# A change to a kernel

A Trainium2 kernel in Tile. Each change is traced through the code before it is run; then its result is given, and at the end why.

## The inputs

From the reference program:

~~~python
D_MODEL = 1024
BATCH = 1
SEQ = 256
DEPTH = 2
D_NSA = 512
D_LRU = 512
D_CONV = 512
D_MIX = D_NSA + D_LRU + D_CONV
HEAD_DIM = 64
N_HEADS = D_NSA // HEAD_DIM
N_KV = 2
N_REP = N_HEADS // N_KV
KV_W = N_KV * HEAD_DIM
L_CMP = 32
S_CMP = 16
CMP_HIDDEN = 256
L_SLC = 64
K_SEL = 16
WINDOW = 512
Q_BLOCK = 128
N_BRANCH = 3
ROPE_THETA = 10000.0
LRU_BLOCKS = 8
LRU_BLOCK_W = D_LRU // LRU_BLOCKS
LRU_CONV = 4
LRU_C = 8.0
CONV_K = 31
EPS = 1e-6
NEG = -1e30
FORCE = 1e4
COL_SIZES = (D_NSA, KV_W, KV_W, KV_W, KV_W, KV_W, KV_W, N_HEADS * N_BRANCH,
             D_NSA, D_LRU, D_LRU, D_CONV, D_CONV, D_CONV)
N_IN = D_NSA * 2 + KV_W * 6 + N_HEADS * N_BRANCH + D_LRU * 2 + D_CONV * 3
DEPTH_2 = 1
GRID_W = 64
CTX_LEN = 256
N_MOD = 6
MLA_HEADS = 4
MLA_Q_RANK = 256
MLA_KV_RANK = 128
MLA_NOPE = 128
MLA_ROPE = 64
MLA_V = 128
MLA_QK = MLA_NOPE + MLA_ROPE
ROPE_AXIS = MLA_ROPE // 2
ROPE_BASE = 10000.0
ML_HEADS = 4
ML_QK = 64
ML_V = 128
ML_CHUNK = 64
CONV_W = 3
PEER_HEADS = 8
def setup_inputs(seed=0):
    out = dict(first_inputs(seed))
    for name, value in second_inputs(seed + 1).items():
        if name != "x":
            out[name + "_2"] = value
    return out
def setup_inputs(seed=0):
    import zlib
    import numpy as np
    out = dict(_drawn_inputs(seed))
    spreads = {}
    factors = {'norm_g': 3.872,
     'b_gate': 8.0,
     'cmp_pos': 8.0,
     'lru_b_a': 8.0,
     'lru_b_i': 8.0,
     'conv_dw_b': 3.957,
     'conv_ln_g': 6.725,
     'conv_ln_b': 7.409,
     'final_g': 2.676,
     'b_ada_2': 5.685,
     'g_norm1_2': 8.0,
     'g_cq_2': 8.0,
     'g_ckv_2': 8.0,
     'g_qn_2': 8.0,
     'g_kn_2': 8.0,
     'b_igate_2': 64.0,
     'g_mlstm_2': 64.0,
     'g_norm2_2': 29.051}
    for name, (base, spread) in spreads.items():
        noise = np.random.default_rng([zlib.crc32(name.encode()), seed]).standard_normal(out[name].shape)
        drawn = base * np.exp(spread * noise) if base else spread * noise
        out[name] = __import__('jax').numpy.asarray(drawn.astype(out[name].dtype))
    for name, factor in factors.items():
        out[name] = (out[name] * factor).astype(out[name].dtype)
    return out
~~~

## The kernel

This version passes the check below. Parts that the changes do not touch are left out, as marked.

~~~python
import numpy as np
import concourse.bacc as bacc
import concourse.bass as bass
import concourse.tile as tile
from concourse import mybir
from concourse.bass_utils import run_bass_kernel_spmd
F32 = mybir.dt.float32
F32R = mybir.dt.float32r
BF = mybir.dt.bfloat16
F16 = mybir.dt.float16
I32 = mybir.dt.int32
U32 = mybir.dt.uint32
AF = mybir.ActivationFunctionType
ALU = mybir.AluOpType
AX = mybir.AxisListType
PSUM = bass.MemoryType.PSUM
T = 256
D = 1024
EPS = 1e-6
NEG = -1e30
MAGIC = 1597463007.0
QC, KCC, VCC, KSC, VSC, KWC, VWC, GC, ZNC, UC, ZLC, GAC, GBC, ZCC = (
# ... lines 23 to 31 left out
_o = 0
for _n, _w in (("fg", 8), ("g1", 8), ("g2", 8), ("gcq", 2), ("gckv", 1), ("gqn", 1), ("gqr", 1),
               ("gkn", 1), ("gkr", 1), ("cqk", 12), ("bada", 48), ("c", 16)):
    PB2[_n] = (_o, _o + _w)
    _o += _w
NPB2 = _o
CN = {}
# ... lines 39 to 44 left out
NCN = _o
def _ktile(w, n):
    k, m = w.shape
    return w.reshape(k // 128, 128, m // n, n).transpose(2, 1, 0, 3)
def _pk(w):
    return w.reshape(w.shape[0] // 128, 128, w.shape[1]).transpose(1, 0, 2)
def _vec(v):
    return v.reshape(-1, 128).T
def constants():
    c = np.zeros((128, NCN), np.float32)
    def put(name, v):
        a, b = CN[name]
        c[:, a:b] = v
# ... lines 58 to 62 left out
    def perm(blk):
        m = np.zeros((128, 128))
        half = blk // 2
        for b in range(0, 128, blk):
            for i in range(half):
                m[b + half + i, b + i] = -1.0
                m[b + i, b + half + i] = 1.0
        return m
# ... lines 71 to 87 left out
        tt = b * 128 + p
# ... lines 89 to 95 left out
HP = [g * 4 + j for j in range(4) for g in range(2)]
def pack(inp):
# ... lines 98 to 105 left out
    tiles = []
# ... lines 107 to 121 left out
    rows = np.concatenate([hc, 512 + ar(1024)])
    wo = f["w_out"][:, rows]
    o["woa"] = np.stack([_ktile(wo[l][:1024], 128) for l in range(2)])
    o["wob"] = np.stack([_ktile(wo[l][1024:], 256) for l in range(2)])
    o["pw2"] = np.stack([_pk(f["conv_w_pw2"][l]) for l in range(2)])
    o["cw1"] = np.stack([np.stack([_pk(f["cmp_w1"][l, a]) for a in range(2)]) for l in range(2)])
    w2 = np.stack([np.stack([_pk(f["cmp_w2"][l, a]) for a in range(2)]) for l in range(2)])
# ... lines 129 to 136 left out
    def put(l, name, v):
        a, b = PB1[name]
        pb[l, :, a:b] = v
# ... lines 140 to 153 left out
    def put2(name, v):
        a, b = PB2[name]
        pb2[:, a:b] = v
    put2("fg", _vec(f["final_g"]))
    put2("g1", _vec(f["g_norm1_2"][0]))
    put2("g2", _vec(f["g_norm2_2"][0]))
# ... lines 160 to 163 left out
        put2(nm + "n", g[:128, None])
        put2(nm + "r", np.concatenate([g[128:], g[128:]])[:, None])
    put2("cqk", f["conv_qk_2"][0].T.reshape(4, 128, 3).transpose(1, 0, 2).reshape(128, 12))
    put2("bada", _vec(f["b_ada_2"][0]))
    put2("c", np.stack([_vec(f["c_2"][0]), _vec(f["c_ctx_2"])], axis=-1).reshape(128, 16))
    o["pb2"] = pb2
    wi = f["w_in_2"][0]
    kr = 384 + ar(64)
    gc2 = 1984 + ar(16)
    t2 = [ar(128), 128 + ar(128), 256 + ar(128)] + [448 + i * 128 + ar(128) for i in range(4)]
    w2 = np.zeros((8, 128, 8, 128), np.float32)
    w2[:7] = _ktile(wi[:, np.concatenate(t2)], 128)
    w2[7, :, :, 0:80] = _pk(wi[:, np.concatenate([kr, gc2])])
    o["w2t"] = w2
    o["w2v"] = _pk(wi[:, 960:1472])
    o["w2o"] = _pk(wi[:, 1472:1984])
    o["bif"] = np.concatenate([f["b_igate_2"][0].reshape(-1), f["b_fgate_2"][0].reshape(-1)])[None]
    o["gml"] = f["g_mlstm_2"]
    uq = f["w_uq_2"][0]
    uc = [h * 192 + ar(128) for h in range(4)]
    uc += [np.concatenate([h * 192 + 128 + ar(64) for h in (2 * r, 2 * r + 1)]) for r in range(2)]
    o["wuq"] = _pk(uq[:, np.concatenate(uc)])
    ukv = f["w_ukv_2"][0]
    kc = [h * 256 + ar(128) for h in range(4)] + [h * 256 + 128 + ar(128) for h in range(4)]
    o["wukv"] = ukv[:, np.concatenate(kc)]
    o["wo2"] = _ktile(f["w_out_2"][0], 128)
    o["wada"] = f["w_ada_2"][0].reshape(8, 128, 6, 4, 256).transpose(2, 0, 1, 3, 4)
    o["wpq"] = _ktile(f["w_pq_2"][0], 128)
    o["subk"] = f["sub_keys_2"][0].reshape(16, 128, 128).transpose(2, 0, 1)
    u = f["expert_u_2"][0]
    o["eu"] = u.reshape(128, 128, 8, 128).transpose(0, 3, 2, 1)
    o["ev"] = f["expert_v_2"][0].reshape(128, 128, 1024)
    return {k: np.ascontiguousarray(v) for k, v in o.items()}
P = dict(glu=10, kv=31, kk=36, q=41, cmp=46, cmpd=5, w1n=52, cv0=35, cvd=35, att=65, attd=5,
         mix=130, woa=135, ln=145, pw2=160, wob=165, mod=5, m1=5, m2=5, sp=25, L0=10, L1=200, S=380, B=500, rt=2, g0=-20, ga=80, gb=150, gc=130)
def program(tc, A, dbg=lambda *a: None, stop=99):
    nc = tc.nc
    act, dve, pe, pool = nc.scalar, nc.vector, nc.tensor, nc.gpsimd
    cnt = [0]
    def at(us):
        tc.cur_priority = 1000 + int(us * 1000)
    def mk(p, shape, dt=F32, tag=None, bufs=None):
        cnt[0] += 1
        kw = {} if bufs is None else {"bufs": bufs}
        return p.tile(list(shape), dt, name=f"{tag}_{cnt[0]}", tag=tag, **kw)
    def mm(out, lhsT, rhs, start, stop):
        pe.matmul(out, lhsT, rhs, start=start, stop=stop)
    def tr(out, in_, ident):
        pe.transpose(out, in_, ident)
    def stt(out, a, s, b, op0, op1, e=None):
        (e or dve).scalar_tensor_tensor(out, a, s, b, op0=op0, op1=op1)
    def ts(out, a, s1, s2, op0, op1=ALU.bypass, e=None):
        (e or dve).tensor_scalar(out, a, s1, s2, op0=op0, op1=op1)
    def tt(out, a, b, op, e=None):
        (e or dve).tensor_tensor(out, a, b, op=op)
    mul, add, sub = ALU.mult, ALU.add, ALU.subtract
    at(0)
    cp = tc.alloc_tile_pool(name="cp", bufs=1)
    wp = tc.alloc_tile_pool(name="wp", bufs=1)
    XT = mk(cp, [128, 8, T], tag="XT")
    for k in range(0, 8, 2):
        nc.sync.dma_start(XT[:, k:k + 2], A["xT"][:, k:k + 2])
    cst = mk(cp, [128, NCN], tag="cst")
    nc.sync.dma_start(cst[:, 0:256], A["const"][:, 0:256])
    def C(name):
        a, b = CN[name]
        return cst[:, a:b]
    ident, ones = C("ident"), C("ones")
    pb1 = [mk(cp, [128, NPB1], tag=f"pb1{l}") for l in range(2)]
# ... lines 233 to 237 left out
    def P1(l, name):
        a, b = PB1[name]
        return pb1[l][:, a:b]
    def P2(name):
        a, b = PB2[name]
        return pb2[:, a:b]
# ... lines 244 to 247 left out
    LOAD_LEAD, SPLIT_LEAD = 25000, 6000
    NRAW, NSP, NWA, NWM = 5, 3, 2, 2
    def wload(src, shape, tag="w", bufs=NRAW, pl=wp):
        p = tc.cur_priority
        tc.cur_priority = max(p - LOAD_LEAD, 2000)
        w = mk(pl, shape, tag=tag, bufs=bufs)
        nc.sync.dma_start(w, src)
        tc.cur_priority = p
        return w
    def wsplit(src, shape, tag="w"):
        w = wload(src, shape, tag)
        p = tc.cur_priority
        tc.cur_priority = max(p - SPLIT_LEAD, 0)
        hi = mk(wp, shape, F32R, tag=tag + "h", bufs=NSP)
        act.activation(hi, w, AF.Copy)
        lo = mk(wp, shape, F32R, tag=tag + "l", bufs=NSP)
        tt(lo, w, hi.bitcast(F32), sub)
        tc.cur_priority = p
        return hi, lo
    def mm3(out, pairs, first=True, last=True):
        n = len(pairs)
        for i, (ah, al, bh, bl) in enumerate(pairs):
            mm(out, ah, bh, first and i == 0, False)
            mm(out, ah, bl, False, False)
            mm(out, al, bh, False, last and i == n - 1)
    def rsqrt(p, v, shape, tag, bufs=2):
        y = mk(p, shape, I32, tag=tag + "y", bufs=bufs)
        ts(y, v.bitcast(I32), -0.5, MAGIC, mul, add)
        y = y.bitcast(F32)
        hv = mk(p, shape, tag=tag + "h", bufs=bufs)
        ts(hv, v, -0.5, None, mul)
        t = mk(p, shape, tag=tag + "t", bufs=bufs)
        for _ in range(3):
            tt(t, y, y, mul)
            tt(t, t, hv, mul)
            stt(y, t, 1.5, y, add, mul)
        return y
    ps = tc.alloc_tile_pool(name="ps", bufs=2, space=PSUM)
    PB = dict(acc=3, s=2, t=2, c=1)
    def psum(tag, shape):
        return mk(ps, shape, tag=tag, bufs=PB[tag])
    def total(p, srcs, square, scales=None):
# ... lines 290 to 307 left out
        return r[0:32 * c], 32 * c
    def token_sums(p, srcs, scales=None):
        r, c = total(p, srcs, True, scales)
        acc = psum("s", [128, 2])
        for b in range(2):
            mm(acc[:, b:b + 1], r[:, b * 128:b * 128 + 128], ones[0:c, 0:1], True, True)
        return acc
    def spread(p, y):
        bc = psum("t", [128, T])
        for b in range(2):
            dg = mk(p, [128, 128], tag="dg", bufs=2)
            ts(dg, ident, y[:, b:b + 1], None, mul)
            mm(bc[:, b * 128:b * 128 + 128], ones, dg, True, True)
        return bc
    def norm_rstd(p, srcs, dim, eps=EPS):
        acc = token_sums(p, srcs)
        v = mk(p, [128, 2], tag="nv", bufs=2)
        ts(v, acc, 1.0 / (32 * dim), eps, mul, add)
        return spread(p, rsqrt(p, v, [128, 2], "n"))
    hh = mk(cp, [128, 8, T], F32R, tag="hh")
    hl = mk(cp, [128, 8, T], F32R, tag="hl")
    def norm_apply(p, src, gain, shift=None, hi=hh, lo=hl, bc=None):
        if bc is None:
            bc = norm_rstd(p, [src[:, k] for k in range(8)], D)
        for k in range(0, 8, 2):
            t = mk(p, [128, 2, T], tag="tmp2", bufs=2)
            for q in range(2):
                stt(t[:, q], src[:, k + q], gain[:, k + q:k + q + 1], bc, mul, mul)
            if shift is None:
                act.activation(hi[:, k:k + 2], t, AF.Copy)
                tt(lo[:, k:k + 2], t, hi[:, k:k + 2].bitcast(F32), sub)
            else:
                for q in range(k, k + 2):
                    act.activation(hi[:, q], t[:, q - k], AF.Identity, bias=shift[:, q:q + 1])
                    stt(lo[:, q], t[:, q - k], shift[:, q:q + 1], hi[:, q].bitcast(F32), add, sub)
    b1 = tc.alloc_tile_pool(name="b1", bufs=1)
    lo64, hi64, full = slice(0, 64), slice(64, 128), slice(0, 128)
    def slot(tag, n, dt=F32, bufs=1):
        return mk(b1, [128, SLOTS[tag]], dt, tag=tag, bufs=bufs)[:, 0:n]
    SLOTS = dict(g1=2048, g2=2048, g3=2048, g4=2048, g5=2048, g6=2048, gz4=1024, cz=1024, lu=2180, cs=512, silc=258,
# ... lines 348 to 371 left out
    def tables():
# ... lines 373 to 378 left out
        BIG = 12582912.0
        HALFPI = 1.5707963267948966
        PI_IN = 3.1415925
        for dst, q in ((sinT, 0.0), (cosT, 0.25)):
            n = mk(b1, [128, T], tag="tmp", bufs=3)
            ts(n, ang, 1.0 / (2 * np.pi), q, mul, add)
            ts(n, n, BIG, BIG, add, sub)
            r = mk(b1, [128, T], tag="tmp", bufs=3)
            stt(r, n, -C1, ang, mul, add)
            stt(r, n, -C2, r, mul, add)
            stt(r, n, -C3, r, mul, add)
            if q:
                ts(r, r, HALFPI, None, add)
            ts(r, r, PI_IN, -PI_IN, ALU.min, ALU.max)
            act.activation(dst, r, AF.Sin)
    lrc, hba, hbi, dwb2, hlb = [], [], [], [], []
    def small_params():
        ab = mk(b1, [128, 2, 4], tag="spa")
        for l in range(2):
            act.activation(ab[:, l], P1(l, "lam"), AF.Abs)
        act.activation(ab, ab, AF.Exp, scale=-1.0)
        act.activation(ab, ab, AF.Ln, bias=1.0)
        for l in range(2):
            rl = mk(b1, [128, 4], tag="spr", bufs=2)
            ts(rl, P1(l, "lam"), -1.0, 0.0, mul, ALU.max)
            c = mk(b1, [128, 4], tag=f"lrc{l}")
            tt(c, ab[:, l], rl, add)
            ts(c, c, -4.0, None, mul)
            nm = mk(b1, [128, 4], tag=f"lrn{l}")
            ts(nm, c, -1.0, None, mul)
            lrc.append((c, nm))
            for lst, name, w in ((hba, "ba", 4), (hbi, "bi", 4), (hlb, "lnb", 4)):
                h = mk(b1, [128, w], tag=f"h{name}{l}")
                ts(h, P1(l, name), 0.5, None, mul)
                lst.append(h)
            h = mk(b1, [128, 4], tag=f"dwb{l}")
            ts(h, P1(l, "dwb"), 2.0, None, mul)
            dwb2.append(h)
    def layer(l, L):
        at(L)
        norm_apply(b1, XT, P1(l, "ng"))
        if l == 0:
            at(L + P["sp"])
            small_params()
            tables()
        def proj2(i, t=None):
            acc = psum("acc", [128, 2, T])
            for q in range(2):
                if t is not None:
                    at(L + t + 2.6 * q)
                wh, wl = wsplit(A["w1"][l, i + q], [128, 8, 128])
                mm3(acc[:, q], [(wh[:, k], wl[:, k], hh[:, k], hl[:, k]) for k in range(8)])
            if t is not None:
                at(L + t + 5.2)
            return acc
        def rope(acc, n, outs):
            u = mk(b1, [128, 2, T], tag="tmp2", bufs=2)
            act.activation(u[:, 0:n], acc[:, 0:n], AF.Copy)
            rot = psum("s", [128, 2, T])
            mm(rot[:, 0:n], C("perm1"), u[:, 0:n], True, True)
            t2 = mk(b1, [128, 2, T], tag="tmp2b", bufs=2)
            tt(t2[:, 0:n], rot[:, 0:n], sinT[:, None, :].broadcast_to([128, n, T]), mul)
            tt(u[:, 0:n], u[:, 0:n], cosT[:, None, :].broadcast_to([128, n, T]), mul)
            for dst, sl in outs:
                tt(dst, u[sl, 0:n], t2[sl, 0:n], add)
        for i in (0, 2):
            gb = proj2(2 * i, P["glu"] + 5.2 * i)
            th = mk(b1, [128, 2, T], tag="tmp2", bufs=2)
            act.activation(th, gb, AF.Tanh, scale=0.5)
            ga = proj2(2 * i + 2, P["glu"] + 5.2 + 5.2 * i)
            stt(uc[:, i:i + 2, 30:], th, 1.0, ga, add, mul)
        g5 = slot("g5", 2048).rearrange("p (w n) -> p w n", w=2)
        cv = g5[:, 0].rearrange("p (i t) -> p i t", i=4)
# ... lines 452 to 515 left out
        for i, (k0, k1) in enumerate(((0, 3), (3, 6), (6, 8))):
            at(L + P["w1n"] + 3.7 * i)
            wnh, wnl = wsplit(A["w1n"][l, :, k0:k1], [128, k1 - k0, 280])
            for b in range(2):
                bs = slice(b * 128, b * 128 + 128)
                mm3(nacc[b], [(hh[:, k, bs], hl[:, k, bs], wnh[:, k - k0], wnl[:, k - k0]) for k in range(k0, k1)],
                    k0 == 0, k1 == 8)
        bgb = mk(b1, [128, 24], tag="bgb", bufs=2)
# ... lines 524 to 543 left out
        def lru_in(i):
            u = proj2(8 + i)
            act.activation(ul[:, i:i + 2, 3:], u, AF.Copy)
        def lru_gates(i):
            act.activation(xc[:, i], ul[:, i, 0:T], AF.Identity, scale=lcw[:, i * 4:i * 4 + 1], bias=lcb[:, i:i + 1])
            for j in range(1, 4):
                stt(xc[:, i], ul[:, i, j:j + T], lcw[:, i * 4 + j:i * 4 + j + 1], xc[:, i], mul, add)
            rp = psum("s", [128, 2, T])
            for w in range(2):
                mm(rp[:, w], wai[:, w, i], xc[:, i], True, True)
            act.activation(tha[:, i], rp[:, 0], AF.Tanh, scale=0.5, bias=hba[l][:, i:i + 1])
            act.activation(thi[:, i], rp[:, 1], AF.Tanh, scale=0.5, bias=hbi[l][:, i:i + 1])
# ... lines 556 to 572 left out
        def zpair(i):
            acc = proj2(20 + i)
            th = mk(b1, [128, 2, T], tag="tmp2", bufs=2)
            act.activation(th, acc, AF.Tanh, scale=0.5)
            stt(gz[:, i:i + 2] if i < 8 else gzc[:, i - 8:i - 6], th, 1.0, acc, add, mul)
        onat = []
        def attend(b):
# ... lines 580 to 586 left out
            for bi in (1, 2):
                ops = psum("t", [128, 512])
                step = 2 - b
                for jj in range(0, 4, step):
# ... lines 591 to 595 left out
                    nh = 2 * step
                    s2 = sps.rearrange("p a g k -> p (a g) k")
                    mx = mk(b1, [128, 4], tag="mxs", bufs=4)
                    dve.tensor_reduce(mx[:, 0:nh], s2, axis=AX.X, op=ALU.max)
                    ts(mx[:, 0:nh], mx[:, 0:nh], -0.125, None, mul)
                    pr = mk(b1, [128, nh, nk], tag="pr", bufs=3)
                    for i in range(nh):
                        act.activation(pr[:, i], s2[:, i], AF.Exp, bias=mx[:, i:i + 1], scale=0.125,
                                       accum_out=sums[:, bi, 2 * jj + i:2 * jj + i + 1])
                    yield
                    pT = psum("acc", [128, 4, 128])
                    for i in range(nh):
# ... lines 608 to 638 left out
            dve.tensor_reduce(sums[:, 0], pc[b][:, :, 0:15], axis=AX.X, op=add)
            yield
            pct = psum("acc", [128, 2, 128])
            for i in range(2):
# ... lines 643 to 653 left out
            tt(ow, ocp.rearrange("p a (h d) -> p (a h) d", d=64), gsb[:, :, None].broadcast_to([128, 8, 64]), mul)
            tt(o8, o8, ow, add)
        other = [lambda: lru_in(0), lambda: lru_in(2), lambda: lru_gates(0), lambda: zpair(4), lambda: lru_gates(1),
                 lambda: zpair(6), lambda: lru_gates(2), lambda: zpair(8), lambda: lru_gates(3), lambda: zpair(10),
                 lru_scan, lambda: zpair(0), lambda: zpair(2)]
        n = 0
        for b in range(2):
            for _ in attend(b):
                at(L + P["att"] + P["attd"] * n)
                if n > 0 and other:
                    other.pop(0)()
                n += 1
        for f in other:
            f()
        g6 = slot("g6", 2048, F32R).rearrange("p (w i t) -> p w i t", w=2, i=4)
        mch, mcl = g6[:, 0], g6[:, 1]
        def pick(i):
            return (hh, hl, i) if i < 8 else (mch, mcl, i - 8)
        def msplit(i, src):
            h, lo, j = pick(i)
            act.activation(h[:, j:j + 2], src, AF.Copy)
            tt(lo[:, j:j + 2], src, h[:, j:j + 2].bitcast(F32), sub)
        at(L + P["mix"])
        for i in (0, 2):
            tt(gz[:, 4 + i:6 + i], xc[:, i:i + 2], gz[:, 4 + i:6 + i], mul)
            msplit(4 + i, gz[:, 4 + i:6 + i])
        for b in range(2):
            bs = slice(b * 128, b * 128 + 128)
            yps = psum("t", [128, 4, 128])
            for j in range(4):
                tr(yps[:, j], onat[b][:, j * 128:(j + 1) * 128], ident)
            tt(gz[:, 0:4, bs], yps, gz[:, 0:4, bs], mul)
        for i in (0, 2):
            msplit(i, gz[:, i:i + 2])
        for n in range(0, 8, 2):
            acc = psum("acc", [128, 2, T])
            for q in range(2):
                at(L + P["woa"] + 2.6 * (n + q))
                wh, wl = wsplit(A["woa"][l, n + q], [128, 8, 128])
                mm3(acc[:, q], [(wh[:, k], wl[:, k], hh[:, k], hl[:, k]) for k in (4, 5, 6, 7, 0, 1, 2, 3)])
            stt(XT[:, n:n + 2], acc, 0.5, XT[:, n:n + 2], mul, add)
        at(L + P["ln"])
        r, _ = total(b1, [cv[:, k] for k in range(4)], False)
        mu = psum("s", [128, T])
        mm(mu, ones, r, True, True)
        for i in range(4):
            stt(cv[:, i], mu, -1.0 / (32 * 512), cv[:, i], mul, add)
        bc = norm_rstd(b1, [cv[:, k] for k in range(4)], 512, 4 * EPS)
        pw = [wload(A["pw2"][l, :, k:k + 2], [128, 2, 512], "wa", NWA, b1) for k in (0, 2)]
        for i in range(4):
            stt(cv[:, i], cv[:, i], P1(l, "lng")[:, i:i + 1], bc, mul, mul)
            th = mk(b1, [128, T], tag="tmp", bufs=3)
            act.activation(th, cv[:, i], AF.Tanh, scale=0.5, bias=hlb[l][:, i:i + 1])
            ts(cv[:, i], cv[:, i], P1(l, "lnb")[:, i:i + 1], None, add)
            stt(cv[:, i], th, 1.0, cv[:, i], add, mul)
        at(L + P["pw2"])
        for n in (0, 2):
            acc = psum("acc", [128, 2, T])
            for q in range(2):
                for k in range(4):
                    mm(acc[:, q], pw[k // 2][:, k % 2, (n + q) * 128:(n + q + 1) * 128], cv[:, k], k == 0, k == 3)
            stt(gzc[:, n:n + 2], acc, 0.5, gzc[:, n:n + 2], mul, mul)
            msplit(8 + n, gzc[:, n:n + 2])
        for n2 in range(4):
            at(L + P["wob"] + 2.6 * n2)
            wh, wl = wsplit(A["wob"][l, n2], [128, 4, 256])
            acc = psum("acc", [128, 2, T])
            for q in range(2):
                s = slice(q * 128, q * 128 + 128)
                mm3(acc[:, q], [(wh[:, k, s], wl[:, k, s], mch[:, k], mcl[:, k]) for k in range(4)])
            stt(XT[:, n2 * 2:n2 * 2 + 2], acc, 0.5, XT[:, n2 * 2:n2 * 2 + 2], mul, add)
    modt = mk(cp, [128, 48, 2], tag="modt")
    mg = {}
    def modulation():
        sc = slot("silc", 256).rearrange("p (k w) -> p k w", k=8)
        def prep():
            nc.sync.dma_start(pb2, A["pb2"])
            cT = P2("c").rearrange("p (k w) -> p k w", w=2)
            pool.memset(sc, 0.0)
            s2 = sc[:, :, 0:2]
            act.activation(s2, cT, AF.Tanh, scale=0.5)
            stt(s2, s2, 1.0, cT, add, mul)
            ts(s2, s2, 0.5, None, mul)
        def part(m):
            acc = psum("c", [128, 256])
            for k in range(8):
                w = wload(A["wada"][m, k], [128, 4, 256], "wm", NWM, b1)
                for j in range(4):
                    pe.matmul(acc[32 * j:32 * j + 32], sc[:, k], w[:, j], start=k == 0, stop=k == 7,
                              tile_position=(0, 32 * j))
            rows = slot("rows", 256)
            act.activation(rows, acc, AF.Copy)
            tp = psum("c", [128, 2, 128])
            for q in range(2):
                tr(tp[:, q], rows[:, q * 128:q * 128 + 128], ident)
            src = tp.rearrange("p q (j w) -> p j q w", w=32)[:, :, :, 0:2]
            tt(modt[:, m * 8:m * 8 + 8].rearrange("p (j q) w -> p j q w", q=2), src,
               P2("bada")[:, m * 8:m * 8 + 8].rearrange("p (j q) -> p j q", q=2)[:, :, :, None].broadcast_to([128, 4, 2, 2]), add)
            for nm, m_, w, g in (("lat", 1, 0, "g1"), ("ctx", 1, 1, "g1"), ("pr", 4, 0, "g2")):
                if m == m_:
                    g_ = mk(cp, [128, 8], tag="mg" + nm)
                    stt(g_, modt[:, m * 8:m * 8 + 8, w], 1.0, P2(g), add, mul)
                    mg[nm] = g_
        return [prep] + [lambda m=m: part(m) for m in (1, 0, 2, 4, 3, 5)]
    def second(S):
        dbg("modt", modt)
        at(S - 15)
        CX = slot("g1", 2048).rearrange("p (k t) -> p k t", k=8)
        nc.sync.dma_start(CX, A["ctxT"])
        chh = slot("g2", 2048, F32R).rearrange("p (k t) -> p k t", k=8)
        chl = slot("g3", 2048, F32R).rearrange("p (k t) -> p k t", k=8)
        H = [(chh, chl), (hh, hl)]
        at(S + 1)
        norm_apply(b1, CX, mg["ctx"], modt[:, 0:8, 1], hi=chh, lo=chl)
        at(S)
        xs = [XT[:, k] for k in range(8)]
        fg = P2("fg")
        s1, s2 = token_sums(b1, xs), token_sums(b1, xs, fg)
        v1 = mk(b1, [128, 2], tag="nv", bufs=2)
        ts(v1, s1, 1.0 / (32 * D), EPS, mul, add)
        s2s = mk(b1, [128, 2], tag="s2s")
        ts(s2s, s2, 1.0 / (32 * D), None, mul)
        y1 = rsqrt(b1, v1, [128, 2], "n")
        v2 = mk(b1, [128, 2], tag="nv", bufs=2)
        tt(v2, y1, y1, mul)
        tt(v2, v2, s2s, mul)
        ts(v2, v2, EPS, None, add)
        y2 = rsqrt(b1, v2, [128, 2], "n")
        tt(y2, y1, y2, mul)
        fgl = mk(b1, [128, 8], tag="fgl")
        tt(fgl, fg, mg["lat"], mul)
        norm_apply(b1, XT, fgl, modt[:, 0:8, 0], bc=spread(b1, y2))
        at(S + 20)
        bc = spread(b1, y1)
        for k in range(8):
            stt(XT[:, k], XT[:, k], fg[:, k:k + 1], bc, mul, mul)
        dbg("x1", XT)
        dbg("hctx", chh.bitcast(F32))
        dbg("hlat", hh.bitcast(F32))
        maskp = []
        for d, nm in ((0, "rmask"), (1, "cmask")):
            t = mk(b1, [128, 128], BF, tag=f"mkp{d}")
            ts(t, C(nm), -1.0, None, mul)
            maskp.append(t)
        bif = mk(b1, [128, 16], tag="bif")
        nc.sync.dma_start(bif, A["bif"].broadcast_to([128, 16]))
        def proj(w, tiles, t):
            acc = psum("acc", [128, 2, T])
            h, lo = H[w]
            for q, i in enumerate(tiles):
                at(t + 2.6 * q)
                wh, wl = wsplit(A["w2t"][i], [128, 8, 128])
                mm3(acc[:, q], [(wh[:, k], wl[:, k], h[:, k], lo[:, k]) for k in range(8)])
            at(t + 2.6 * len(tiles))
            return acc
        def natural(name, w, t):
            accs = [psum("acc", [128, 512]) for _ in range(2)]
            h, lo = H[w]
            for i, k0 in enumerate(range(0, 8, 2)):
                at(t + 2.6 * i)
                wh, wl = wsplit(A[name][:, k0:k0 + 2], [128, 2, 512])
                for b in range(2):
                    bs = slice(b * 128, b * 128 + 128)
                    mm3(accs[b], [(h[:, k, bs], lo[:, k, bs], wh[:, k - k0], wl[:, k - k0]) for k in (k0, k0 + 1)],
                        k0 == 0, k0 == 6)
            return accs
        GT = mk(b1, [128, 4, 16], tag="GT")
        va = slot("lu", 2080).rearrange("p (q h v) -> p q h v", q=4, h=4)
        pool.memset(va[:, :, :, 128:129], 1.0)
        km = slot("cz", 1024).rearrange("p (r w t) -> p r w t", r=2, w=2)
        qz = slot("gz4", 1024).rearrange("p (r e t) -> p r e t", r=2, e=2)
        pool.memset(qz, 0.0)
        ckv = slot("pr", 512, bufs=3).rearrange("p (w t) -> p w t", w=2)
        krr = slot("pr", 512, bufs=3).rearrange("p (w t) -> p w t", w=2)
        skr = slot("pr", 512, bufs=3).rearrange("p (w t) -> p w t", w=2)
        cq = slot("tmp2b", 512, bufs=2).rearrange("p (w t) -> p w t", w=2)
        cqk = P2("cqk")
        cu = [slot(t, T + 2) for t in ("silc", "rows", "ang")]
        for c_ in cu:
            pool.memset(c_[:, 0:1], 0.0)
            pool.memset(c_[:, T + 1:], 0.0)
        ci = [0]
        def conv3(acc, i, outs):
            u = cu[ci[0] % 3]
            ci[0] += 1
            act.activation(u[:, 1:T + 1], acc, AF.Copy)
            y = mk(b1, [128, T], tag="tmp", bufs=3)
            act.activation(y, u[:, 0:T], AF.Copy, scale=cqk[:, 3 * i:3 * i + 1])
            for j in (1, 2):
                stt(y, u[:, j:j + T], cqk[:, 3 * i + j:3 * i + j + 1], y, mul, add)
            th = mk(b1, [128, T], tag="tmp", bufs=3)
            act.activation(th, y, AF.Tanh, scale=0.5)
            for dst, sl in outs:
                stt(dst, th[sl], 1.0, y[sl], add, mul)
        def gates(w, acc):
            gt = slot("hidr", T)[0:16]
            act.copy(gt, acc[64:80])
            gp = psum("t", [128, 2, 16])
            for b in range(2):
                tr(gp[:, b], gt[:, b * 128:b * 128 + 128], ident[0:16, 0:16])
            tt(GT[:, 2 * w:2 * w + 2], gp, bif[:, None, :].broadcast_to([128, 2, 16]), add)
        def kvr(w, t):
            acc = proj(w, (2, 7), t)
            act.activation(ckv[:, w], acc[:, 0], AF.Copy)
            gates(w, acc[:, 1])
            act.activation(skr[0:64, w], acc[0:64, 1], AF.Square)
            for sl in (lo64, hi64):
                act.activation(krr[sl, w], acc[0:64, 1], AF.Copy, scale=P2("gkr")[lo64])
        def keys(w, t):
            acc = proj(w, (5, 6), t)
            for r in range(2):
                conv3(acc[:, r], 2 + r, [(km[:, r, w], full)])
        def values(w, t):
            for b, acc in enumerate(natural("w2v", w, t)):
                act.activation(va[:, w * 2 + b, :, 0:128], acc.rearrange("p (h v) -> p h v", v=128), AF.Copy)
        kvr(0, S + 4)
        keys(0, S + 9)
        values(0, S + 14)
        X = S + 25
        accq = proj(1, (0, 1), X)
        act.activation(cq, accq, AF.Copy)
        kvr(1, X + 5)
        def rope2(u, dst):
            rot = psum("s", [128, T])
            mm(rot, C("perm2"), u, True, True)
            t1 = mk(b1, [128, T], tag="tmp", bufs=3)
            tt(t1, u, C("cos2"), mul)
            t2 = mk(b1, [128, T], tag="tmp", bufs=3)
            tt(t2, rot, C("sin2"), mul)
            tt(dst, t1, t2, add)
        at(X + 11)
        lf = mk(b1, [128, 4, 8], tag="lf")
        zf = GT[:, :, 8:16]
        act.activation(lf, zf, AF.Abs)
        act.activation(lf, lf, AF.Exp, scale=-1.0)
        act.activation(lf, lf, AF.Ln, bias=1.0)
        mn = mk(b1, [128, 4, 8], tag="mn")
        ts(mn, zf, 0.0, None, ALU.min)
        tt(lf, mn, lf, sub)
        Fp = psum("c", [128, 4, 8])
        before = {0: (((1, 2, 3), (0, 1, 2)), ((2, 3), (0, 1)), ((3,), (0,))),
                  1: (((0, 2), (1, 3)), ((3,), (0,)), ((2, 3), (0, 1)), ((2,), (1,)))}
        def tiles(v, ix, dl):
            return v[:, ix[0]:ix[-1] + 1:(ix[1] - ix[0] if len(ix) > 1 else 1), dl]
        for d in range(2):
            dl = slice(d * 4, d * 4 + 4)
            mm(Fp[:, :, dl], C("ltri") if d == 0 else C("utri"), lf[:, :, dl], True, False)
            for n, (dst, src) in enumerate(before[d]):
                mm(tiles(Fp, dst, dl), ones, tiles(lf, src, dl), False, n == len(before[d]) - 1)
        Fs = mk(b1, [128, 4, 8], tag="Fs")
        dve.tensor_copy(Fs, Fp)
        av = mk(b1, [128, 4, 8], tag="av")
        tt(av, GT[:, :, 0:8], Fs, sub)
# ... lines 907 to 929 left out
        for w in range(2):
            bc = norm_rstd(b1, [ckv[:, w]], 128)
            stt(ckv[:, w], ckv[:, w], P2("gckv"), bc, mul, mul)
        bc = norm_rstd(b1, [cq[:, k] for k in range(2)], 256)
        for i in range(2):
            stt(cq[:, i], cq[:, i], P2("gcq")[:, i:i + 1], bc, mul, mul)
        wkv = wload(A["wukv"], [128, 1024])
        wuq = [wload(A["wuq"][:, k], [128, 768]) for k in range(2)]
# ... lines 938 to 942 left out
        for h in range(4):
# ... lines 944 to 946 left out
            act.activation(sq, acc, AF.Square)
            act.activation(kn[:, h], acc, AF.Copy, scale=P2("gkn"))
            for q in range(4):
                qs = slice(q * 128, q * 128 + 128)
# ... lines 951 to 960 left out
        u = mk(b1, [128, 2, T], tag="tmp2", bufs=2)
        act.activation(u, accr, AF.Copy, scale=P2("gqr"))
        for r in range(2):
            rope2(u[:, r], qr[:, r])
        ssq = psum("t", [128, 2, 4])
        for h in range(0, 4, 2):
# ... lines 967 to 971 left out
            act.activation(sq, acc, AF.Square)
            act.activation(qn[:, h:h + 2], acc, AF.Copy, scale=P2("gqn"))
            for q in range(2):
                for b in range(2):
# ... lines 976 to 982 left out
        v = mk(b1, [128, 24], tag="ssv")
        ts(v[:, 0:16], ssk.rearrange("p h q -> p (h q)"), 1.0 / 192, EPS, mul, add)
        ts(v[:, 16:24], ssq.rearrange("p b h -> p (b h)"), 1.0 / 192, EPS, mul, add)
        rk = rsqrt(b1, v, [128, 24], "rk", 1)
        rq = mk(b1, [128, 8], tag="rq")
        ts(rq, rk[:, 16:24], 192.0 ** -0.5, None, mul)
# ... lines 989 to 991 left out
        for h in range(4):
            bc = psum("s", [128, 512])
            for q in range(4):
                dg = mk(b1, [128, 128], tag="dg", bufs=2)
                ts(dg, ident, rk[:, h * 4 + q:h * 4 + q + 1], None, mul)
                mm(bc[:, q * 128:(q + 1) * 128], ones, dg, True, True)
            tt(kn[:, h], kn[:, h], bc, mul)
            hs = (lo64, hi64)[h % 2]
            tt(krz[hs, h], krf[hs], bc[hs], mul)
        accq = proj(1, (3, 4), X + 10)
        for r in range(2):
            conv3(accq[:, r], r, [(qz[0:64, r, 0], lo64), (qz[64:128, r, 1], hi64)])
        keys(1, X + 15)
        values(1, X + 20)
        gmb = slot("pc", 512)
        nc.sync.dma_start(gmb, A["gml"].broadcast_to([128, 512]))
# ... lines 1008 to 1014 left out
        for h in range(4):
# ... lines 1016 to 1035 left out
            for kt in range(4):
                mm(o, vml[:, kt, h * 128:(h + 1) * 128], pTs[:, kt], kt == 0, kt == 3)
            act.activation(chh[:, h], o, AF.Copy)
            tt(chl[:, h], o, chh[:, h].bitcast(F32), sub)
        hs = [slot(t, 512).rearrange("p (h v) -> p h v", h=4) for t in ("vsw", "kv")]
        for r in range(2):
# ... lines 1042 to 1047 left out
            for d in range(2):
                W = []
                for e in range(2):
# ... lines 1051 to 1058 left out
                    E = slot("wm", 1024, bufs=NWM).rearrange("p (q t c) -> p q t c", q=4, t=2)
# ... lines 1060 to 1089 left out
        for b in range(2):
            bs = slice(b * 128, b * 128 + 128)
            ss = mk(b1, [128, 4], tag=f"ss{b}")
            for h in range(4):
                junk = mk(b1, [128, 128], tag="dg", bufs=2)
                act.activation(junk, hs[b][:, h], AF.Square, accum_out=ss[:, h:h + 1])
            ts(ss, ss, 1.0 / 128, EPS, mul, add)
            y = rsqrt(b1, ss, [128, 4], f"rl{b}", 1)
            ts(y, y, 0.5, None, mul)
            tt(hs[b], hs[b], y[:, :, None].broadcast_to([128, 4, 128]), mul)
# ... lines 1100 to 1102 left out
            for h in range(4):
                tr(tp[:, h], hs[b][:, h], ident)
            act.activation(chh[:, 4:8, bs], tp, AF.Copy)
            tt(chl[:, 4:8, bs], tp, chh[:, 4:8, bs].bitcast(F32), sub)
        dbg("mix", chh.bitcast(F32))
        gt1 = modt[:, 16:24, 0]
        for n in range(8):
            at(X + 95 + 2.6 * n)
            wh, wl = wsplit(A["wo2"][n], [128, 8, 128])
            acc = psum("acc", [128, T])
            mm3(acc, [(wh[:, k], wl[:, k], chh[:, k], chl[:, k]) for k in range(8)])
            stt(XT[:, n], acc, gt1[:, n:n + 1], XT[:, n], mul, add)
        dbg("x2", XT)
        at(X + 117)
        norm_apply(b1, XT, mg["pr"], modt[:, 24:32, 0])
        dbg("h2h", hh.bitcast(F32))
        b1.release()
    def peer(B):
        pp = tc.alloc_tile_pool(name="pp", bufs=1, reuse_waits="tile")
        ab = tc.alloc_tile_pool(name="ab", bufs=3, reuse_waits="tile")
        pq = tc.alloc_tile_pool(name="pq", bufs=2, space=PSUM, reuse_waits="tile")
        QB = dict(u=2, v=4, g=2)
        def pst(tag, shape):
            return mk(pq, shape, tag=tag, bufs=QB[tag])
# ... lines 1127 to 1133 left out
        def top16(v, ix, src, n):
            dve.max(v[:, 0:8], src)
            dve.max_index(ix[:, 0:8], v[:, 0:8], src)
            w = mk(pp, [128, n], tag="tmp", bufs=2)
            dve.match_replace(w, v[:, 0:8], src, -3e38)
            dve.max(v[:, 8:16], w)
            dve.max_index(ix[:, 8:16], v[:, 8:16], w)
        for q4 in range(4):
            sp = [pst("g", [128, 4, 128]) for b in range(2)]
            for i2 in range(0, 4, 2):
                acc = pst("u", [128, 2, T])
                for q in range(2):
                    hp = q4 * 4 + i2 + q
                    at(B + 2.6 * hp)
                    wh, wl = wsplit(A["wpq"][hp], [128, 8, 128])
                    mm3(acc[:, q], [(wh[:, k], wl[:, k], hh[:, k], hl[:, k]) for k in range(8)])
                qs = mk(pp, [128, 2, T], tag="ah", bufs=2)
                act.activation(qs, acc, AF.Copy)
                for q in range(2):
                    hp = q4 * 4 + i2 + q
                    for b in range(2):
                        mm(sp[b][:, i2 + q], qs[:, q, b * 128:b * 128 + 128], sk[:, hp], True, True)
            at(B + 10.4 * q4 + 12)
            for b in range(2):
                for ii in range(4):
                    hp = q4 * 4 + ii
                    top16(sv[b][:, hp], si[b][:, hp], sp[b][:, ii], 128)
        at(B + 60)
        xn = XT.rearrange("p k t -> p (k t)").rearrange("p (b d) -> p b d", b=2)
        xp = [pst("v", [128, 4, 128]) for _ in range(4)]
        for b in range(2):
            for k in range(8):
                tr(xp[b * 2 + k // 4][:, k % 4], XT[:, k, b * 128:b * 128 + 128], ident)
        for i in range(4):
            act.activation(xn[:, i // 2, (i % 2) * 512:(i % 2) * 512 + 512],
                           xp[i].rearrange("p a b -> p (a b)"), AF.Copy)
        AT = {}
        def phase_u(i, t):
            if i % 32 == 0:
                AT[i // 32] = mk(ab, [128, 32, T], tag="A", bufs=3)
            acc = pst("u", [128, 2, T])
            for q in range(2):
                at(t + 2.6 * q)
                wh, wl = wsplit(A["eu"][i + q], [128, 8, 128])
                mm3(acc[:, q], [(wh[:, k], wl[:, k], hh[:, k], hl[:, k]) for k in range(8)])
            act.activation(AT[i // 32][:, i % 32:i % 32 + 2], acc, AF.Gelu)
        idx = {n: mk(pp, [128, T], F16, tag="ix" + n) for n in ("i", "j", "gh", "gl")}
# ... lines 1181 to 1234 left out
        def gmul(m0, nm, t, dt):
            i0, w = m0 * 32, nm * 32
            for t0 in range(0, T, 8):
                at(t + dt * t0 / T)
                tk = slice(t0, t0 + 8)
                def bc(n, w):
                    return idx[n][:, None, tk].broadcast_to([128, w, 8])
                J = mk(pp, [128, 128, 8], F16, tag="cand", bufs=2)
                tt(J, iox, bc("j", 128), ALU.is_equal)
                I = mk(pp, [128, w, 8], F16, tag="I", bufs=1)
                tt(I, iox[:, i0:i0 + w], bc("i", w), ALU.is_equal)
                ig = mk(pp, [128, 2, w, 8], F16, tag="oh", bufs=2)
                tt(ig[:, 0], I, bc("gh", w), mul)
                tt(ig[:, 1], I, bc("gl", w), mul)
                gp = pst("g", [128, w, 8])
                for q in range(8):
# ... lines 1251 to 1256 left out
        def phase_v(i, t):
# ... lines 1258 to 1265 left out
            for q in range(2):
                at(t + 2.6 * q)
                vh, vl = wsplit(A["ev"][i + q], [128, 1024])
                st, sp = i + q == 0, i + q == 127
                for b in range(2):
                    bs = slice(b * 128, b * 128 + 128)
# ... lines 1272 to 1275 left out
                    for d in range(2):
                        ds = slice(d * 512, d * 512 + 512)
                        mm(vacc[b * 2 + d], al[:, q, bs], vh[:, ds], False, sp)
        U = B + 43
        t = U
        routing(U + P["rt"])
        for i in range(0, 96, 2):
            phase_u(i, t)
            t += 5.2
            if i == 62:
                gmul(0, 2, t + P["g0"], P["ga"])
        gmul(2, 1, t + 2, P["gb"])
        for i in range(0, 32, 2):
            phase_v(i, t)
            t += 5.2
        for i in range(96, 128, 2):
            phase_u(i, t)
            t += 5.2
        gmul(3, 1, t + 2, P["gc"])
        for i in range(32, 128, 2):
            phase_v(i, t)
            t += 5.2
        fin = mk(ab, [128, 6, 512], tag="A", bufs=3)
        gtb = fin[:, 4:6]
        for hf in range(2):
            gp = pst("g", [128, 512])
            for k in range(4):
                gc = mk(pp, [128, 128], tag="gc", bufs=1)
                dve.tensor_copy(gc, modt[:, 40 + hf * 4 + k, 0:1].broadcast_to([128, 128]))
                mm(gp[:, k * 128:k * 128 + 128], gc, ident, True, True)
            act.activation(gtb[:, hf], gp, AF.Copy)
        for b in range(2):
            for d in range(2):
                o = fin[:, b * 2 + d]
                tt(o, vacc[b * 2 + d], gtb[:, d], mul)
                tt(o, o, xn[:, b, d * 512:d * 512 + 512], add)
                nc.sync.dma_start(A["out"][b * 128:b * 128 + 128, d * 512:d * 512 + 512], o)
        pq.release()
        ab.release()
        pp.release()
    steps = modulation()
    at(P["mod"])
    for f in steps[0:3]:
        f()
    layer(0, P["L0"])
    at(P["L1"] + P["m1"])
    for f in steps[3:5]:
        f()
    layer(1, P["L1"])
    at(P["S"] + P["m2"])
    for f in steps[5:7]:
        f()
    second(P["S"])
    ps.release()
    peer(P["B"])
    wp.release()
    cp.release()
def kernel(**inputs):
    packed = pack(inputs)
    nc = bacc.Bacc("TRN2", target_bir_lowering=False, num_devices=1)
    A = {k: nc.dram_tensor(k, v.shape, mybir.dt.from_np(v.dtype), kind="ExternalInput").ap() for k, v in packed.items()}
    A["out"] = nc.dram_tensor("out", (T, D), F32, kind="ExternalOutput").ap()
    with tile.TileContext(nc, schedule_with_timeline_sim=True) as tc:
        program(tc, A)
    r = run_bass_kernel_spmd(nc, [packed], core_ids=[0])
    return np.asarray(r.results[0]["out"]).reshape(1, T, D)
~~~

## The check

Each version is built for the chip and then run in the instruction-level simulator with its race detector on. The run must end, and the outputs must be finite and agree with the reference within bounds. A version can fail by a data race, a semaphore race, a deadlock, NaN or inf, wrong values, a read of memory that it has not written, or a refusal by the build. The simulator fills memory that was never written with NaN and refuses most reads of bytes that still belong to an earlier tile. Tile gives a tile its slot at its first write; tiles of one tag take their slots in the order in which the code first writes them, while other ready work may be reordered; a deadlock over slots is found when the kernel is built.

## Change 1, to the kernel above

~~~diff
--- before.py
+++ after.py
@@ -195,7 +195,7 @@
     o["ev"] = f["expert_v_2"][0].reshape(128, 128, 1024)
     return {k: np.ascontiguousarray(v) for k, v in o.items()}
 P = dict(glu=10, kv=31, kk=36, q=41, cmp=46, cmpd=5, w1n=52, cv0=35, cvd=35, att=65, attd=5,
-         mix=130, woa=135, ln=145, pw2=160, wob=165, mod=5, m1=5, m2=5, sp=25, L0=10, L1=200, S=380, B=500, rt=2, g0=-20, ga=80, gb=150, gc=130)
+         mix=130, woa=135, ln=145, pw2=160, wob=165, mod=5, m1=5, m2=5, sp=25, L0=10, L1=200, S=380, B=500, cx=125, h1=2, h2=6, X=12, rt=2, g0=-20, ga=80, gb=150, gc=130)
 def program(tc, A, dbg=lambda *a: None, stop=99):
     nc = tc.nc
     act, dve, pe, pool = nc.scalar, nc.vector, nc.tensor, nc.gpsimd
@@ -414,7 +414,7 @@
             h = mk(b1, [128, 4], tag=f"dwb{l}")
             ts(h, P1(l, "dwb"), 2.0, None, mul)
             dwb2.append(h)
-    def layer(l, L):
+    def layer(l, L, hook=lambda n: None):
         at(L)
         norm_apply(b1, XT, P1(l, "ng"))
         if l == 0:
@@ -685,7 +685,12 @@
             tt(gz[:, 0:4, bs], yps, gz[:, 0:4, bs], mul)
         for i in (0, 2):
             msplit(i, gz[:, i:i + 2])
+        hook(0)
         for n in range(0, 8, 2):
+            if n == P["h1"]:
+                hook(1)
+            if n == P["h2"]:
+                hook(2)
             acc = psum("acc", [128, 2, T])
             for q in range(2):
                 at(L + P["woa"] + 2.6 * (n + q))
@@ -706,6 +711,7 @@
             act.activation(th, cv[:, i], AF.Tanh, scale=0.5, bias=hlb[l][:, i:i + 1])
             ts(cv[:, i], cv[:, i], P1(l, "lnb")[:, i:i + 1], None, add)
             stt(cv[:, i], th, 1.0, cv[:, i], add, mul)
+        hook(3)
         at(L + P["pw2"])
         for n in (0, 2):
             acc = psum("acc", [128, 2, T])
@@ -755,41 +761,16 @@
                     stt(g_, modt[:, m * 8:m * 8 + 8, w], 1.0, P2(g), add, mul)
                     mg[nm] = g_
         return [prep] + [lambda m=m: part(m) for m in (1, 0, 2, 4, 3, 5)]
-    def second(S):
+    def second(C0, S):
         dbg("modt", modt)
-        at(S - 15)
+        at(C0 - 15)
         CX = slot("g1", 2048).rearrange("p (k t) -> p k t", k=8)
         nc.sync.dma_start(CX, A["ctxT"])
         chh = slot("g2", 2048, F32R).rearrange("p (k t) -> p k t", k=8)
         chl = slot("g3", 2048, F32R).rearrange("p (k t) -> p k t", k=8)
         H = [(chh, chl), (hh, hl)]
-        at(S + 1)
+        at(C0)
         norm_apply(b1, CX, mg["ctx"], modt[:, 0:8, 1], hi=chh, lo=chl)
-        at(S)
-        xs = [XT[:, k] for k in range(8)]
-        fg = P2("fg")
-        s1, s2 = token_sums(b1, xs), token_sums(b1, xs, fg)
-        v1 = mk(b1, [128, 2], tag="nv", bufs=2)
-        ts(v1, s1, 1.0 / (32 * D), EPS, mul, add)
-        s2s = mk(b1, [128, 2], tag="s2s")
-        ts(s2s, s2, 1.0 / (32 * D), None, mul)
-        y1 = rsqrt(b1, v1, [128, 2], "n")
-        v2 = mk(b1, [128, 2], tag="nv", bufs=2)
-        tt(v2, y1, y1, mul)
-        tt(v2, v2, s2s, mul)
-        ts(v2, v2, EPS, None, add)
-        y2 = rsqrt(b1, v2, [128, 2], "n")
-        tt(y2, y1, y2, mul)
-        fgl = mk(b1, [128, 8], tag="fgl")
-        tt(fgl, fg, mg["lat"], mul)
-        norm_apply(b1, XT, fgl, modt[:, 0:8, 0], bc=spread(b1, y2))
-        at(S + 20)
-        bc = spread(b1, y1)
-        for k in range(8):
-            stt(XT[:, k], XT[:, k], fg[:, k:k + 1], bc, mul, mul)
-        dbg("x1", XT)
-        dbg("hctx", chh.bitcast(F32))
-        dbg("hlat", hh.bitcast(F32))
         maskp = []
         for d, nm in ((0, "rmask"), (1, "cmask")):
             t = mk(b1, [128, 128], BF, tag=f"mkp{d}")
@@ -866,10 +847,37 @@
         def values(w, t):
             for b, acc in enumerate(natural("w2v", w, t)):
                 act.activation(va[:, w * 2 + b, :, 0:128], acc.rearrange("p (h v) -> p h v", v=128), AF.Copy)
-        kvr(0, S + 4)
-        keys(0, S + 9)
-        values(0, S + 14)
-        X = S + 25
+        yield
+        kvr(0, C0 + 15)
+        yield
+        keys(0, C0 + 21)
+        yield
+        values(0, C0 + 27)
+        yield
+        at(S)
+        xs = [XT[:, k] for k in range(8)]
+        fg = P2("fg")
+        s1, s2 = token_sums(b1, xs), token_sums(b1, xs, fg)
+        v1 = mk(b1, [128, 2], tag="nv", bufs=2)
+        ts(v1, s1, 1.0 / (32 * D), EPS, mul, add)
+        s2s = mk(b1, [128, 2], tag="s2s")
+        ts(s2s, s2, 1.0 / (32 * D), None, mul)
+        y1 = rsqrt(b1, v1, [128, 2], "n")
+        v2 = mk(b1, [128, 2], tag="nv", bufs=2)
+        tt(v2, y1, y1, mul)
+        tt(v2, v2, s2s, mul)
+        ts(v2, v2, EPS, None, add)
+        y2 = rsqrt(b1, v2, [128, 2], "n")
+        tt(y2, y1, y2, mul)
+        fgl = mk(b1, [128, 8], tag="fgl")
+        tt(fgl, fg, mg["lat"], mul)
+        norm_apply(b1, XT, fgl, modt[:, 0:8, 0], bc=spread(b1, y2))
+        at(S + 20)
+        bc = spread(b1, y1)
+        for k in range(8):
+            stt(XT[:, k], XT[:, k], fg[:, k:k + 1], bc, mul, mul)
+        dbg("x1", XT)
+        X = S + P["X"]
         accq = proj(1, (0, 1), X)
         act.activation(cq, accq, AF.Copy)
         kvr(1, X + 5)
@@ -1321,11 +1329,13 @@
     at(P["L1"] + P["m1"])
     for f in steps[3:5]:
         f()
-    layer(1, P["L1"])
+    two = second(P["L1"] + P["cx"], P["S"])
+    layer(1, P["L1"], lambda n: next(two))
     at(P["S"] + P["m2"])
     for f in steps[5:7]:
         f()
-    second(P["S"])
+    for _ in two:
+        pass
     ps.release()
     peer(P["B"])
     wp.release()
~~~

### Trace

**Step 1. Hunks in order.**
- `P` gains `cx=125, h1=2, h2=6, X=12`.
- `layer` takes `hook`, default a no-op.
- `hook(0)` comes after the msplits. `hook(1)` and `hook(2)` sit in the `woa` loop at n == 2 and n == 6. `hook(3)` follows the `cv` loop, before `pw2`.
- `second(C0, S)` becomes a generator. Context normalisation, masks, slot requests and memsets (`g1`, `g2`, `g3`, `lu`, `cz`, `gz4`, `pr`, `tmp2b`, `silc`, `rows`, `ang`) come before the first `yield`. Then come `kvr(0)`, `keys(0)` and `values(0)`, each followed by a `yield`.
- The latent norm moves behind the fourth `yield`; `X` becomes S + 12; two `dbg` calls go.
- The driver builds `two`, passes `lambda n: next(two)` to layer 1, runs `steps[5:7]`, then drains `two`.

**Step 2. Do the yields match the calls?** The loop `range(0, 8, 2)` visits 0, 2, 4, 6, so `h1` and `h2` each fire once. Hooks 0 to 3 make four `next` calls, and there are four `yield`s. The last call stops after `values(0)`, and `for _ in two: pass` runs the rest. Layer 0 uses the no-op. No `StopIteration` arises.

**Step 3. Are the inputs of the early part ready?** `norm_apply(b1, CX, mg["ctx"], modt[:, 0:8, 1], ...)` needs part 1 (which makes `mg["ctx"]`) and part 0 (columns 0:8). `steps` is `[prep, part 1, part 0, part 2, part 4, part 3, part 5]`, so `steps[0:3]` supplies both before layer 0. `fg` and `XT` are read only after the fourth `yield`, behind the whole of layer 1. The moved reads have their writers.

**Step 4. Priorities.** The hooks call `at(...)` and leave another `cur_priority`. Inside the loop each matmul group calls `at(L + P["woa"] + ...)` again, and after hook 3 comes `at(L + P["pw2"])`. Only ordering preference changes.

**Step 5. Slot tags with one buffer.** `slot(tag, n, dt, bufs=1)` makes a new tile each call. A new tile's first write has to wait until the previous tile of the tag is released, and that release depends on all of the earlier tile's accessors, later-coded ones included. So each tag needs its old tile's last access compared with the new tile's first write.

`g1`, `g2`, `g3`, `lu`, `gz4` and `ang`: the allocations in layer code are left out, so nothing is claimed. `g5` holds `cv`, and `g6` holds `mch`/`mcl`; neither is requested in the early part.

**Step 6. Tag `silc`.** The old tile is `sc = slot("silc", 256)`, made once in `modulation()` and first written by `pool.memset(sc, 0.0)` in `prep`. Every `part(m)` reads it: `pe.matmul(acc[32 * j:32 * j + 32], sc[:, k], w[:, j], ...)`. The last readers are `steps[5:7]`, that is parts 3 and 5, called after `layer(1, ...)`.

The new tile is `cu[0]`, from `cu = [slot(t, T + 2) for t in ("silc", "rows", "ang")]`. Its first write is `pool.memset(c_[:, 0:1], 0.0)`, now coded at hook 0. Before the change this stood behind parts 3 and 5. Now `cu[0]` cannot get its slot until the matmuls of parts 3 and 5 have run. This is only a delay if those parts can run without `cu[0]`; that is the question to close.

**Step 7. Tag `rows`.** `part(m)` does `rows = slot("rows", 256)` and `act.activation(rows, acc, AF.Copy)`. The `rows` tiles of `part` and `cu` come in this write order: parts 1, 0, 2, 4, then `cu[1]` (memset at hook 0), then part 3, then part 5. Tiles of one tag are first written in code order, so part 3's `rows` cannot overtake `cu[1]`. It waits until `cu[1]` is released.

When is `cu[1]` last used? `conv3` takes `cu[ci[0] % 3]`. The calls are:
- `keys(0)`: indices 0, 1.
- `conv3(accq[:, r], ...)`: indices 2, 0.
- `keys(1)`: indices 1, 2.

So `cu[1]` lives until `keys(1, X + 15)`, after the fourth `yield` and deep in the tail of `second`.

**Step 8. Can part 5 pass part 3?** Both use `psum("c", [128, 256])`, and `PB` gives `c=1`. In part 3 the `acc` in `c` is released only after the copy into `rows`, which waits for `cu[1]`. Part 3's `tp` comes next in tag `c`, then part 5's `acc`. So part 5's matmuls, which read `sc`, cannot begin while part 3's `rows` is blocked. `sc` therefore stays unreleased, and `cu[0]` gets no slot.

**Step 9. Can `keys(1)` finish without `cu[0]`?** `keys(0)` with r = 0 runs `act.activation(u[:, 1:T + 1], acc, AF.Copy)` into `cu[0]`, then `y = mk(b1, [128, T], tag="tmp", bufs=3)`, first written by a copy from `u`. Without `cu[0]` this `y` has no first write. Every later `tmp` tile stands behind it in code order, among them the `th` tiles of the layer's `cv` loop, and the `y` of `keys(1)`, which the last reads of `cu[1]` feed. None can be written. So `cu[1]` is never released.

**Step 10. The cycle.** `cu[0]` waits for part 5's matmul on `sc`. That waits for PSUM tag `c`, held by part 3, which waits for the `rows` slot. That slot waits for the last `conv3` on `cu[1]`, which waits in tag `tmp` behind the first `y` of `keys(0)`, and that waits for `cu[0]`. Reordering ready work cannot open this, since every edge is a data dependence, a release, or in-tag order.

**Step 11. Tag `cz`, and the stalled layer.** `km = slot("cz", 1024)` is written in `keys(0)` at hook 2, while `gzc` is still used in `pw2` (`stt(gzc[:, n:n + 2], ...)`). By its size of four chunks `gzc` may own `cz`, which would add a second cycle through `tmp`. Its allocation is left out, so this is not relied on. Independently of it, Step 9 shows the `cv` loop's `th` blocked, so layer 1 itself cannot finish.

**Step 12. Other places.** `kvr(0)` writes `ckv`, `krr` and `skr` in tag `pr` with three buffers. The printed `pr` users in `attend` precede hook 0, so these can be released. `hidr` in `gates` depends on left-out lines. No new operand has an illegal memory: the memsets are on SBUF, and GpSimd touches no PSUM.

**Step 13. Weighing.** The cycle in Step 10 rests on printed lines and holds on every schedule. A cycle over slots is met when the kernel is built, before any values or races could appear. The forecast is a deadlock found by the build.

Verdict before the run: it deadlocks (chance of passing: 3 in 100).

### Result

The version deadlocked.

~~~text
DeadlockException: Deadlock detected!
Tile silc_773_4636 (needed by I-4639, InstMemset from kernel.py::814) is waiting for a slot of tag 'silc' of pool 'b1' (bufs=1); all of that tag's slots are held by silc_19_102.
Tile g5_1035_6030 (needed by I-6031, InstMemset from kernel.py::998) is waiting for a slot of tag 'g5' of pool 'b1' (bufs=1); all of that tag's slots are held by g5_496_3023.
Tile wm_891_5413 (needed by I-5414, InstDMACopy from kernel.py::254) is waiting for a slot of tag 'wm' of pool 'b1' (bufs=2); all of that tag's slots are held by wm_889_5401, wm_890_5407.
Tile gz4_768_4630 (needed by I-4631, InstMemset from kernel.py::806) is waiting for a slot of tag 'gz4' of pool 'b1' (bufs=1); all of that tag's slots are held by gz4_579_3610.
Tile rows_886_5394 (needed by I-5395, InstActivation from kernel.py::751) is waiting for a slot of tag 'rows' of pool 'b1' (bufs=1); all of that tag's slots are held by rows_774_4637.
Tile wh_874_5315 (needed by I-5316, InstActivation from kernel.py::262) is waiting for a slot of tag 'wh' of pool 'wp' (bufs=3); all of that tag's slots are held by wh_862_5219, wh_866_5251, wh_870_5283.
Tile w_996_5880 (needed by I-5881, InstDMACopy from kernel.py::254) is waiting for a slot of tag 'w' of pool 'wp' (bufs=5); all of that tag's slots are held by w_873_5313, w_934_5597, w_937_5627, w_941_5659, w_944_5689.
If the tiles on a line above must be live at the same time, raise bufs= for their tag or give some of them another tag.
  line 1348, in kernel: with tile.TileContext(nc, schedule_with_timeline_sim=True) as tc:
~~~

## Trying a fix

Step 10 found this cycle: `silc_773` waits for `silc_19` (`sc`), which part 5 still reads, and part 3's `rows_886` waits for `rows_774` (`cu[1]`). One cure is therefore to put parts 3 and 5 before the early `cu` memsets; running them beside parts 2 and 4 needs no extra memory.

~~~diff
--- before.py
+++ after.py
@@ -1328,11 +1328,8 @@
     layer(0, P["L0"])
     at(P["L1"] + P["m1"])
-    for f in steps[3:5]:
+    for f in steps[3:7]:
         f()
     two = second(P["L1"] + P["cx"], P["S"])
     layer(1, P["L1"], lambda n: next(two))
-    at(P["S"] + P["m2"])
-    for f in steps[5:7]:
-        f()
     for _ in two:
         pass
~~~

All uses of `sc` and of the `rows` tiles of `part` now stand before hook 0, so `cu[0]` and `cu[1]` get slots without work coded later. Parts 3 and 5 need only `prep` and the same tags as parts 2 and 4; no space is added. `qz` can wait for `gz4_579`, which `pw2` likely releases as `gzc`. The remaining risk is `km` in tag `cz`, whose earlier owner is left out; the held `gz4` makes a second cycle unlikely. Chance of passing: 87 in 100.

The patched version passed the check.

The pass confirms that with parts 3 and 5 coded before `layer(1, ...)` the ring is gone and no second fault was hidden behind it; the patched version was not run on a chip. The patch cures the fault for the check and keeps every hook. It gives up the late place and the priority `S + m2` of parts 3 and 5, and leaves `m2` unused. Coding them at hook 0, ahead of `next(two)`, is another place. That `pw2` frees `gz4_579` and what `cz` held were guesses at left-out lines.

## Why change 1 failed

The rule that decides the case is in the check's statement: a tile takes its slot at its first write, and tiles of one tag are first written in code order. With one buffer, a new tile therefore waits for accesses of the old one even when they are coded later. Before the change, parts 3 and 5 ran ahead of `second(P["S"])`, so every read of `sc` and every `rows` tile of `part` was coded before the memsets of `cu`.

On a chip. The build stops while the instructions are being ordered, so no program exists and nothing reaches a chip.

The trace in hindsight. The forecast was right. Steps 6 to 10 decided it, and they hold: `sc` and `cu[0]` share `silc`, part 3's `rows` stands behind `cu[1]`, and tags `c` and `tmp` close the ring. The message prints the `silc` and `rows` waits as traced; the edges through `c` and `tmp` come from the code, for it has no line for either. Its `g5` line fits Step 11's finding that layer 1 stalls. Step 11's second cycle through `cz` rested on a left-out allocation; the patched version still codes `keys(0)` at hook 2, before `pw2`, and passes, so no such cycle arises. Step 5 left `gz4` open. The patched version still memsets `qz` at hook 0, so that placement alone is not a deadlock.

To carry over. When code that requests slots is moved, list for each tag every older tile still to be accessed and every tile now coded after it. More buffers do not lift the order of first writes: `tmp` has three and is still in the ring. Then check that their remaining work can finish without the new tile.
